# A change to a kernel

A Trainium2 kernel in raw Bass. Each change is traced through the code before it is run; then its result is given, and at the end why.

## The inputs

From the reference program:

~~~python
D_MODEL = 1024
BATCH = 1
SEQ = 256
DEPTH = 1
SSM_WIDTH = D_MODEL // 2
SSM_GROUP = 16
SSM_GROUPS = SSM_WIDTH // SSM_GROUP
SSM_STATE = 64
ATTN_HEAD_DIM = 64
ATTN_HEADS = D_MODEL // (2 * ATTN_HEAD_DIM)
ATTN_WIDTH = ATTN_HEADS * 2 * ATTN_HEAD_DIM
Q_BLOCK = 128
IN_WIDTH = SSM_WIDTH + 3 * ATTN_WIDTH + 2 * D_MODEL
N_EXPERTS = 32
TOP_K = 4
D_FF = D_MODEL
SWIGLU_ALPHA = 1.702
SWIGLU_LIMIT = 7.0
MOE_BLOCK = 256
NORM_EPS = 1e-5
kernel_name = "hybrid_s5_diffattn_moe_block"
_drawn_inputs = setup_inputs
def setup_inputs(seed: int = 0) -> dict:
    key = jax.random.key(seed)
    ks = jax.random.split(key, 32)
    L, D, G, H, P = DEPTH, D_MODEL, SSM_GROUPS, SSM_GROUP, SSM_STATE
    nrm = lambda k, shape, s: jax.random.normal(k, shape, jnp.float32) * s
    lam_im0 = jnp.pi * jnp.arange(P, dtype=jnp.float32)
    return {
        "x": nrm(ks[0], (BATCH, SEQ, D), 1.0),
        "norm1_gain": 1.0 + nrm(ks[1], (L, D), 0.01),
        "w_in": nrm(ks[2], (L, D, IN_WIDTH), D ** -0.5),
        "lambda_re": -0.5 + nrm(ks[3], (L, G, P), 0.01),
        "lambda_im": lam_im0 + nrm(ks[4], (L, G, P), 0.01),
        "log_dt": jax.random.uniform(ks[5], (L, G), jnp.float32, math.log(1e-3), math.log(1e-1)),
        "ssm_b_re": nrm(ks[6], (L, G, P, H), (2 * H) ** -0.5),
        "ssm_b_im": nrm(ks[7], (L, G, P, H), (2 * H) ** -0.5),
        "ssm_c_re": nrm(ks[8], (L, G, H, P), P ** -0.5),
        "ssm_c_im": nrm(ks[9], (L, G, H, P), P ** -0.5),
        "ssm_d": nrm(ks[10], (L, G, H), 1.0),
        "w_glu": nrm(ks[11], (L, SSM_WIDTH, SSM_WIDTH), SSM_WIDTH ** -0.5),
        "b_glu": nrm(ks[12], (L, SSM_WIDTH), 0.01),
        "q_norm_gain": 1.0 + nrm(ks[13], (L, ATTN_HEAD_DIM), 0.01),
        "k_norm_gain": 1.0 + nrm(ks[14], (L, ATTN_HEAD_DIM), 0.01),
        "lambda_q1": nrm(ks[15], (L, ATTN_HEAD_DIM), 0.1),
        "lambda_k1": nrm(ks[16], (L, ATTN_HEAD_DIM), 0.1),
        "lambda_q2": nrm(ks[17], (L, ATTN_HEAD_DIM), 0.1),
        "lambda_k2": nrm(ks[18], (L, ATTN_HEAD_DIM), 0.1),
        "subln_gain": 1.0 + nrm(ks[19], (L, 2 * ATTN_HEAD_DIM), 0.01),
        "w_proj_ssm": nrm(ks[20], (L, SSM_WIDTH, D), SSM_WIDTH ** -0.5),
        "w_proj_attn": nrm(ks[21], (L, ATTN_WIDTH, D), ATTN_WIDTH ** -0.5),
        "w_out": nrm(ks[22], (L, D, D), D ** -0.5),
        "norm2_gain": 1.0 + nrm(ks[23], (L, D), 0.01),
        "w_router": nrm(ks[24], (L, D, N_EXPERTS), D ** -0.5),
        "b_router": nrm(ks[25], (L, N_EXPERTS), 0.01),
        "w_exp1": nrm(ks[26], (L, N_EXPERTS, D, 2 * D_FF), D ** -0.5),
        "b_exp1": nrm(ks[27], (L, N_EXPERTS, 2 * D_FF), 0.01),
        "w_exp2": nrm(ks[28], (L, N_EXPERTS, D_FF, D), D_FF ** -0.5),
        "b_exp2": nrm(ks[29], (L, N_EXPERTS, D), 0.01),
    }
def setup_inputs(seed=0):
    import zlib
    import numpy as np
    out = dict(_drawn_inputs(seed))
    spreads = {}
    factors = {'lambda_re': 200.0,
     'b_glu': 75.297,
     'k_norm_gain': 3.075,
     'subln_gain': 8.316,
     'b_router': 2.964,
     'b_exp1': 8.0,
     'b_exp2': 50.081,
     'lambda_im': 31.248,
     'log_dt': 31.64,
     'ssm_b_re': 36.232,
     'ssm_b_im': 46.528,
     'ssm_c_re': 30.52,
     'ssm_c_im': 42.376,
     'norm2_gain': 3.179}
    for name, (base, spread) in spreads.items():
        noise = np.random.default_rng([zlib.crc32(name.encode()), seed]).standard_normal(out[name].shape)
        drawn = base * np.exp(spread * noise) if base else spread * noise
        out[name] = __import__('jax').numpy.asarray(drawn.astype(out[name].dtype))
    for name, factor in factors.items():
        out[name] = (out[name] * factor).astype(out[name].dtype)
    return out
~~~

## The kernel

This version passes the check below. Parts that the changes do not touch are left out, as marked.

~~~python
import math
from contextlib import ExitStack
import concourse.bass as bass
from concourse import mybir
ALU = mybir.AluOpType
ACT = mybir.ActivationFunctionType
AX = mybir.AxisListType
F32 = mybir.dt.float32
I32 = mybir.dt.int32
P = 128
D = 1024
S = 256
TT = S // P
KT = D // P
SW = 512
CT = SW // P
NST = 16
HEADS = 8
E = 32
FF = 1024
SLOT = 64
NB = E // 2
N = 512
EPS = 1e-5
LAMBDA_INIT = 0.8 - 0.6 * math.exp(-0.3 * 0)
# ... lines 26 to 32 left out
TWO_PI_2 = 0.0019350051879882812
TWO_PI_3 = 2 * math.pi - TWO_PI_1 - TWO_PI_2
# ... lines 35 to 40 stand in the diff
SSM_AT = {4 + j: j for j in range(NST)}
def hybrid_block(nc, t, out):
    x_d, w_in_d = t["x"], t["w_in"]
    ctx = ExitStack()
    with ctx:
        def sb(name, shape, dt=F32):
            return ctx.enter_context(nc.sbuf_tensor(name, shape, dt))
        def sem(name):
            return ctx.enter_context(nc.semaphore(name))
        bank01 = ctx.enter_context(nc.psum_tensor("bank01", [P, 2, N], F32))
        bank23 = ctx.enter_context(nc.psum_tensor("bank23", [P, 2, N], F32))
        bank = [bank01[:, 0, :], bank01[:, 1, :], bank23[:, 0, :], bank23[:, 1, :]]
# ... lines 53 to 59 stand in the diff
        qs = sb("qs", [P, 2048])
        zT = sb("zT", [P, CT, S])
        sg = sb("sg", [P, 2, TT, D])
        tmp = sb("tmp", [P, 3, 2, S])
        ident = sb("ident", [P, P])
        ones = sb("ones", [P, P])
        before = sb("before", [P, P])
        causal = sb("causal", [P, 3, P])
        iota = sb("iota", [P, 5 * SLOT])
        prow = sb("prow", [P, P])
        pcol = sb("pcol", [P, P])
        bT = sb("bT", [P, CT, 2, P])
# ... lines 72 to 76 left out
        ldt2 = sb("ldt2", [P, 2])
# ... lines 78 to 88 left out
        b_raw = att[:, 0:1024].rearrange("p (r j c) -> p r j c", r=2, j=NST)
        c_raw = att[:, 1024:2048].rearrange("p (r c n) -> p r c n", r=2, c=CT)
# ... lines 91 to 99 left out
        merged = uu[:, :].rearrange("p (t n) -> p t n", t=TT)
# ... lines 101 to 106 left out
        sq_x = sgf[:, 2048:4096].rearrange("p (t n) -> p t n", t=TT)
        turn_t = sgf[:, 0:4096].rearrange("p (a j n) -> p a j n", a=2, j=NST)
        glu_t = sgf[:, 0:1024]
        xT = zT[:, :, :].rearrange("p c n -> p (c n)").rearrange("p (k n) -> p k n", k=KT)
# ... lines 111 to 113 left out
        actT = sgf[:, 1024:2048].rearrange("p (f n) -> p f n", f=KT)
# ... lines 115 to 119 left out
        b1_rows = hT[:, :, :].rearrange("p k n -> p (k n)")
# ... lines 121 to 124 left out
        x_in = sem("x_in")
        prow_in = sem("prow_in")
        bc_in = sem("bc_in")
# ... lines 128 to 130 left out
        w1_in = [sem(f"w1_in{i}") for i in range(W1P)]
        w2_in = [sem(f"w2_in{i}") for i in range(W2P)]
        b1_in = sem("b1_in")
        out_in = sem("out_in")
        zeroed = sem("zeroed")
        consts = sem("consts")
        pool_step = sem("pool_step")
        turns_ready = sem("turns_ready")
        dve_step = sem("dve_step")
        act_step = sem("act_step")
        prow_ready = sem("prow_ready")
        x_sq = sem("x_sq")
        h_ready = sem("h_ready")
        pcol_ps = sem("pcol_ps")
        pcol_ready = sem("pcol_ready")
        hT_ps = sem("hT_ps")
        hT_dve = sem("hT_dve")
        hT_act = sem("hT_act")
        b_ps = sem("b_ps")
        c_ps = sem("c_ps")
        c_read = sem("c_read")
        bT_ready = sem("bT_ready")
        cT_ready = sem("cT_ready")
        sin_in = sem("sin_in")
        sin_ready = sem("sin_ready")
        turn_base = sem("turn_base")
        piece_used = sem("piece_used")
        chunk_read = sem("chunk_read")
# ... lines 159 to 188 left out
        gates_sig = sem("gates_sig")
        merged_s = sem("merged_s")
        mT_ps = sem("mT_ps")
        mT_ready = sem("mT_ready")
# ... lines 193 to 208 left out
        w1_used = sem("w1_used")
        w2_used = sem("w2_used")
# ... lines 211 to 214 left out
        hid_ps = sem("hid_ps")
# ... lines 216 to 230 left out
        ps_y = pair
# ... lines 232 to 234 left out
        x_ss, x_std, x_rs = col(0, 2), col(2, 2), col(4, 2)
# ... lines 236 to 243 left out
        sub_gain, half_pi, eps = col(157), col(158), col(159)
        names = ["ldt", "lr", "li", "k", "r", "q", "pw", "dt", "a", "em1", "mag", "th", "thk", "thr", "sh", "ch",
                 "cos", "sin", "vers", "nr", "ai", "den", "t1", "t2", "cr", "ci"]
        sm = {n: small[:, i, :] for i, n in enumerate(names)}
# ... lines 248 to 252 left out
        def stream_source(i):
            def cut(w, kh, n):
                return w[512 * kh:512 * kh + 512, N * n:N * n + N].rearrange("(k p) n -> p k n", p=P)
            if i < P_GLU:
                return cut(w_in_d[0], i % 2, i // 2)
            if i == P_GLU:
                return cut(t["w_glu"][0], 0, 0)
            if i < P_PATT:
# ... lines 261 to 278 stand in the diff
                sp.dma_start(ring[:, STREAM + i % 4, :].rearrange("p (k n) -> p k n", k=4),
                             stream_source(i)).then_inc(piece_in[i % 4], 16)
# ... lines 281 to 293 stand in the diff
            sp.wait_ge(oT_ps, 4)
            stream_piece(P_PATT)
# ... lines 296 to 336 stand in the diff
        @block.gpsimd
        def _(pool):
            n_step = [0]
            def step(ins):
                n_step[0] += 1
                ins.then_inc(pool_step, 1)
                pool.wait_ge(pool_step, n_step[0])
            nc.gpsimd.memset(prow[:, :], 0.0).then_inc(zeroed, 1)
            nc.gpsimd.memset(att[:, 0:2048], 0.0).then_inc(zeroed, 1)
            pool.wait_ge(zeroed, 2)
# ... lines 347 to 372 left out
            for half in range(2):
                js = slice(8 * half, 8 * half + 8)
                for n, pr, pi in ((64, "t1", "t2"), (128, "th", "thk")):
# ... lines 376 to 386 left out
                    else:
                        nc.gpsimd.tensor_tensor(turn[:, js, 1, n:2 * n], a, b, ALU.add).then_inc(turns_ready, 1)
# ... lines 389 to 412 stand in the diff
                act.wait_ge(hT_ps, b + 1)
# ... lines 414 to 428 stand in the diff
                else:
                    nc.scalar.activation(dst, ps, ACT.Identity, scale=gain).then_inc(t_read, 1)
            for c in range(7):
                act.wait_ge(piece_used, 2 * c + 2)
                ps = chunk_bank(c)
                if c == 0:
                    for tt in range(TT):
                        nc.scalar.copy(u_tok[:, tt, :], ps[:, tt, :]).then_inc(chunk_read, 1)
# ... lines 437 to 440 left out
                elif c < 5:
                    if c >= 2:
                        act.wait_ge(qk_ss, c - 1)
                    for tt in range(TT):
                        nc.scalar.activation(sq[:, tt, :], ps[:, tt, :], ACT.Square).then_inc(qk_sq, 1)
                    act.wait_ge(qk_ss, c)
                    nc.scalar.activation(n_std, n_ss, ACT.Sqrt, bias=eps,
                                         scale=1.0 / 64).then_inc(qk_std, 1)
                    dst, gain = (qT, QG) if c < 3 else (kT, KG)
                    for r in range(2):
                        h = 4 * ((c - 1) % 2) + 2 * r
                        act.wait_ge(t_ps, 2 * c + r + 1)
                        copy_t(dst[:, h:h + 2, :], (t_bank, y_bank)[r][:, :].rearrange("p (h n) -> p h n", h=2), pcol[:, gain:gain + 1])
                else:
                    for tt in range(TT):
# ... lines 456 to 461 stand in the diff
                    for qt in range(2):
                        cs = slice(0, 128) if qt == 0 else slice(128, 384)
# ... lines 464 to 478 stand in the diff
                act.wait_ge(aT_ps, h + 1)
                nc.scalar.copy(aT, t_bank[:, 0:384].rearrange("p (b n) -> p b n", b=3)).then_inc(aT_ready, 1)
                act.wait_ge(o_ps, h + 1)
                for qt in range(2):
                    ps = y_bank[:, 128 * qt:128 * qt + 128]
# ... lines 484 to 489 stand in the diff
            nc.scalar.activation(sgf[:, :], sgf[:, :], ACT.Sigmoid).then_inc(gates_sig, 1)
            for ct in range(CT):
                if ct < 2:
                    act.wait_ge(glu_ps, 1)
                else:
                    act.wait_ge(piece_used, P_GLU + 1)
                nc.scalar.activation(glu_g[:, S * ct:S * ct + S], pair[:, ct // 2, S * (ct % 2):S * (ct % 2) + S], ACT.Sigmoid,
                                     bias=pcol[:, BG + ct:BG + ct + 1]).then_inc(glu_sig, 1)
            act.wait_ge(sout_ready, 1)
            for b in range(4):
                act.wait_ge(oT_ps, b + 1)
                nc.scalar.activation(oT[:, 2 * b:2 * b + 2, :], bank[b][:, :].rearrange("p (h n) -> p h n", h=2), ACT.Identity,
                                     scale=sub_gain).then_inc(oT_ready, 1)
            for b in range(4):
                act.wait_ge(mT_ps, b + 1)
                nc.scalar.copy(hT[:, 2 * b:2 * b + 2, :],
                               bank[b][:, :].rearrange("p (h n) -> p h n", h=2)).then_inc(mT_ready, 1)
            def squares(n):
                act.wait_ge(x1_ready, 2 * n + 2)
# ... lines 509 to 514 stand in the diff
                    for kk in range(2):
# ... lines 516 to 523 stand in the diff
            for tt in range(TT):
                act.wait_ge(top_ready, tt + 1)
                nc.scalar.activation(route[:, 1, tt, :], route[:, 0, tt, :], ACT.Exp,
                                     bias=neg_top[:, tt:tt + 1]).then_inc(gexp, 1)
            act.wait_ge(gT_ps, 1)
            nc.scalar.copy(gateT[:, :], pair[0:E, 0, 0:S]).then_inc(gT_ready, 1)
            def block_work(i):
                for b in range(2):
                    act.wait_ge(g_ready, 2 * i + b + 1)
                    nc.scalar.activation(s_act[:, N * b:N * b + N], g_act[:, N * b:N * b + N], ACT.Sigmoid,
                                         scale=1.702).then_inc(sig_ready, 1)
                for b in range(2):
                    act.wait_ge(actT_ps, 2 * i + b + 1)
                    nc.scalar.copy(actT[:, 4 * b:4 * b + 4, :],
                                   ps_act[:, b, :].rearrange("p (f n) -> p f n", f=4)).then_inc(actT_ready, 1)
                act.wait_ge(put_ps, i + 1)
                act.wait_ge(comb_ps, 2 * i + 2)
                nc.scalar.copy(put, ps_put[:, 0:S]).then_inc(put_ready, 1)
                act.wait_ge(w2_used, (i + 1) * W2P)
                nc.scalar.copy(y_sb, ps_y[:, :, :].rearrange("p c n -> p (c n)")).then_inc(y_ready, 1)
# ... lines 544 to 552 left out
        def _(dve):
            V = nc.vector
            n_step = [0]
            def mark(ins):
                n_step[0] += 1
                ins.then_inc(dve_step, 1)
            def sync():
                dve.wait_ge(dve_step, n_step[0])
            def step(ins):
                mark(ins)
                sync()
            def mul(out, a, b):
# ... lines 565 to 570 stand in the diff
                V.tensor_scalar(h_tok[:, tt, :], x_acc[:, tt, :], x_rs[:, tt:tt + 1], None, ALU.mult).then_inc(h_ready, 1)
            dve.wait_ge(prow_in, 16 * 12)
            V.tensor_copy(prow[LDT:LDT + NST, :].rearrange("j (g p) -> j g p", g=2),
                          ldt2[LDT:LDT + NST, :].unsqueeze(2).to_broadcast([NST, 2, 64])).then_inc(prow_ready, 1)
# ... lines 575 to 586 stand in the diff
                step(V.tensor_scalar(sm["k"], sm["k"], MAGIC, -127.0, ALU.subtract, ALU.max))
# ... lines 588 to 603 left out
            step(V.scalar_tensor_tensor(sm["thr"], sm["thk"], -TWO_PI_1, sm["th"], ALU.mult, ALU.add))
            step(V.scalar_tensor_tensor(sm["thr"], sm["thk"], -TWO_PI_2, sm["thr"], ALU.mult, ALU.add))
            step(V.scalar_tensor_tensor(sm["thr"], sm["thk"], -TWO_PI_3, sm["thr"], ALU.mult, ALU.add))
            V.tensor_scalar(sm["thr"], sm["thr"], -3.14159, 3.14159, ALU.max, ALU.min).then_inc(sin_in, 1)
# ... lines 608 to 735 left out
            dve.wait_ge(act_step, 3)
# ... lines 737 to 743 stand in the diff
                        cs = slice(0, 128) if qt == 0 else slice(128, 384)
                        cf = causal[:, :, :].rearrange("p b n -> p (b n)")
                        ins = V.tensor_tensor_reduce(out=masked[:, m, cs], in0=pair[:, m, cs], in1=cf[:, cs], scale=1.0,
                                                     scalar=-3e38, op0=ALU.add, op1=ALU.max,
                                                     accum_out=s_max[:, 2 * m + qt:2 * m + qt + 1])
# ... lines 749 to 754 stand in the diff
                if h >= 1:
# ... lines 756 to 760 left out
                for qt in range(2):
# ... lines 762 to 767 stand in the diff
                    dve.wait_ge(y_read, 4)
# ... lines 769 to 775 left out
            for tt in range(TT):
                o3 = o_tok[:, tt, :].rearrange("p (h n) -> p h n", h=HEADS)
                mul(o3, o3, o_rs[:, 8 * tt:8 * tt + 8].unsqueeze(2).to_broadcast([P, HEADS, P])).then_inc(o_norm, 1)
            dve.wait_ge(glu_sig, 4)
            zf = zT[:, :, :].rearrange("p c n -> p (c n)")
            mul(zf, zf, glu_g).then_inc(sout_ready, 1)
# ... lines 782 to 797 stand in the diff
                    V.tensor_tensor(xs, xs, ps, ALU.add).then_inc(x1_ready, 1)
            dve.wait_ge(x1_sq, 4)
            V.tensor_tensor(x_ss, x1_parts[:, 0:2], x1_parts[:, 2:4], ALU.add).then_inc(x1_ss, 1)
# ... lines 801 to 877 left out
            def block_work(i, es, bases, first, last):
                if not last:
                    select(i + 1, (2 * i + 2, 2 * i + 3), (0, 0))
                if not is_first(i):
# ... lines 882 to 889 stand in the diff
                    V.tensor_scalar(ua, hid[:, :, :, 1], 7.0, -7.0, ALU.min, ALU.max).then_inc(hid_read, 1)
                for b in range(2):
                    cols = slice(N * b, N * b + N)
                    dve.wait_ge(g_ready, 2 * i + b + 1)
                    dve.wait_ge(hid_read, 2 * i + b + 1)
                    V.scalar_tensor_tensor(u_act[:, cols], u_act[:, cols], 1.0, g_act[:, cols], ALU.add,
                                           ALU.mult).then_inc(um_ready, 1)
                for b in range(2):
                    cols = slice(N * b, N * b + N)
                    dve.wait_ge(um_ready, 2 * i + b + 1)
                    dve.wait_ge(sig_ready, 2 * i + b + 1)
                    mul(u_act[:, cols], u_act[:, cols], s_act[:, cols]).then_inc(act_ready, 1)
                if not last:
                    take_x(i + 1)
                if not first:
                    add_block(i - 1, 0)
                    add_block(i - 1, 1)
# ... lines 907 to 950 left out
        def _(pe):
            T = nc.tensor
            pe.wait_ge(consts, 1)
            pe.wait_ge(h_ready, 2)
            for b in range(4):
                for k in (2 * b, 2 * b + 1):
                    for tt in range(TT):
# ... lines 958 to 976 stand in the diff
            def products(i, lhs, k0, outs, start, stop):
                w_ = piece(i)
                for tt in range(TT):
                    for k in range(4):
                        ins = T.matmul(outs[tt], lhs[:, k0 + k, P * tt:P * tt + P], w_[:, k, :], start=start and k == 0,
                                       stop=stop and k == 3)
                ins.then_inc(piece_used, 1)
# ... lines 984 to 992 stand in the diff
                    elif c > 6:
                        pe.wait_ge(chunk_read, 2 * (c - 4))
                ps = chunk_bank(c)
# ... lines 996 to 1005 left out
            def inputs(j):
                ct, jj = j // 4, j % 4
                if j >= 1:
# ... lines 1009 to 1014 stand in the diff
                ins.then_inc(bu_ps, 1)
            def outputs(j):
                ct, jj = j // 4, j % 4
# ... lines 1018 to 1020 left out
                if jj == 0 and ct >= 1:
                    pe.wait_ge(y_read, ct)
# ... lines 1023 to 1026 left out
            def ssm_slot(p):
                if p in SSM_AT:
                    j = SSM_AT[p]
# ... lines 1030 to 1039 stand in the diff
                    for ps, c0 in ((t_bank, 0), (y_bank, 2)):
                        for ct in (c0, c0 + 1):
# ... lines 1042 to 1100 left out
            pe.wait_ge(chunk_read, 14)
# ... lines 1102 to 1106 left out
                ins.then_inc(oT_ps, 1)
            pe.wait_ge(sout_ready, 1)
# ... lines 1109 to 1126 stand in the diff
                    for kk in range(2):
                        k = 4 * half + 2 * b + kk
                        for tt in range(TT):
                            ps = bank23[:, b, :] if half == 0 else (t_bank, y_bank)[b]
                            ins = T.transpose(ps[:, S * kk + P * tt:S * kk + P * tt + P], x_acc[:, tt, P * k:P * k + P],
                                              ident[:, :])
                    ins.then_inc(h2T_ps, 1)
            def router(half):
                pe.wait_ge(h2T_ready, 4 * half + 4)
                for tt in range(TT):
                    for k in range(4 * half, 4 * half + 4):
# ... lines 1138 to 1150 stand in the diff
            T.matmul(y_bank[:, 0:E], before[:, :], pick[:, 0, :], start=True, stop=True)
            T.matmul(y_bank[:, E:2 * E], ones[:, :], pick[:, 0, :], start=True, stop=False)
            T.matmul(y_bank[:, E:2 * E], before[:, :], pick[:, 1, :], start=False, stop=True)
            T.matmul(y_bank[:, 2 * E:3 * E], ones[:, :], pick[:, 0, :], start=True, stop=False)
            T.matmul(y_bank[:, 2 * E:3 * E], ones[:, :], pick[:, 1, :], start=False, stop=True).then_inc(rank_ps, 1)
# ... lines 1156 to 1167 left out
            def combine(i, tt):
# ... lines 1169 to 1175 left out
                for c in range(2):
                    ps = pair[:, c, :] if tt == 0 else ps_xg[c][:, :]
                    if bias:
                        ins = T.matmul(ps, gateT[:, P * tt:P * tt + P], b2_sb[:, N * c:N * c + N], start=True, stop=True)
                    else:
                        ins = T.matmul(ps, put[:, P * tt:P * tt + P], y_sb[:, N * c:N * c + N], start=True, stop=True)
# ... lines 1182 to 1188 stand in the diff
                    pe.wait_ge(hid_read, 2 * i)
                    pe.wait_ge(actT_ready, 2 * i)
# ... lines 1191 to 1210 stand in the diff
                    gather(i + 1)
                if not first:
# ... lines 1213 to 1232 left out
                for m in range(W2P):
                    if m % 2 == 0:
                        pe.wait_ge(actT_ready, 2 * i + m // 2 + 1)
                    pe.wait_ge(w2_in[m], (i + 1) * 32)
# ... lines 1237 to 1249 stand in the diff
            pe.wait_ge(table_ready, 1)
            extra = pe.value_load(table[0:1, 0:1], min_val=0, max_val=MAX_EXTRA // 2)
            with pe.If(extra > 0):
                with pe.Fori(0, extra) as j:
# ... lines 1254 to 1260 stand in the diff
        "ssm_d", "w_glu", "b_glu", "q_norm_gain", "k_norm_gain", "lambda_q1", "lambda_k1", "lambda_q2", "lambda_k2",
        "subln_gain", "w_proj_ssm", "w_proj_attn", "w_out", "norm2_gain", "w_router", "b_router", "w_exp1", "b_exp1",
# ... lines 1263 to 1278 left out
~~~

## The check

Each version is built for the chip and then run in the instruction-level simulator with its race detector on. The run must end, and the outputs must be finite and agree with the reference within bounds. A version can fail by a data race, a semaphore race, a deadlock, NaN or inf, wrong values, a read of memory that it has not written, or a refusal by the build. The simulator fills memory that was never written with NaN and refuses most reads of bytes that still belong to an earlier tile. The race detector takes semaphore waits and drains, with what follows from them, as order. Queue order serves between TensorE's matmuls and transposes, except in the row-tile case below; on another engine it does not order a compute instruction's write after an earlier compute instruction's read, whatever the distance. It also counts as data races, when nothing orders them, two engines on one PSUM bank and 32-partition quadrant, reads included; two matmuls from different row tiles of one tiling mode into one bank and quadrant; and two Pool instructions in which different Q7 cores both read or both write the same 16 partitions, the cores being counted from each operand's start partition. A wait on an engine's compute instruction covers its earlier compute instructions. Most reads of SBUF or PSUM bytes last written under another tensor's name are refused, padding included.

## Change 1, to the kernel above

~~~diff
--- before.py
+++ after.py
@@ -35,6 +35,7 @@
 NO_SLOT = 4 * SLOT
 MAX_EXTRA = 16
 W1P, W2P = 8, 4
+RING = 16
 STREAM = 12
 LRE, LIM, LDT, G1, BG, DS, SG, QG, KG, G2 = 0, 32, 64, 96, 104, 108, 112, 113, 114, 115
 P_GLU, P_PSSM, P_PATT, P_WOUT, N_PIECES = 22, 23, 25, 29, 33
@@ -53,7 +54,7 @@
         t_bank = ctx.enter_context(nc.psum_tensor("t_bank", [P, N], F32))
         y_bank = ctx.enter_context(nc.psum_tensor("y_bank", [P, N], F32))
         pair = ctx.enter_context(nc.psum_tensor("pair", [P, 2, N], F32))
-        ring = sb("ring", [P, 16, 2048])
+        ring = sb("ring", [P, RING, 2048])
         x_acc = sb("x_acc", [P, TT, D])
         hT = sb("hT", [P, KT, S])
         uu = sb("uu", [P, 2048])
@@ -261,18 +262,36 @@
                 return cut(t["w_proj_ssm"][0], 0, i - P_PSSM)
             if i < P_WOUT:
                 return cut(t["w_proj_attn"][0], (i - P_PATT) % 2, (i - P_PATT) // 2)
-            return cut(t["w_out"][0], (i - P_WOUT) % 2, (i - P_WOUT) // 2)
-        def w1_load(eng, e, k, x):
+            return cut(t["w_out"][0], (i - P_WOUT) // 2, (i - P_WOUT) % 2)
+        def w1_slot(odd, k, x):
+            return (2 * k + x + W1P * odd) % RING
+        def w2_slot(odd, m, x):
+            return 2 * m + x + W1P * odd
+        def w1_load(eng, e, k, x, odd):
             src = t["w_exp1"][0, bass.ds(e, 1), P * k:P * k + P, :].rearrange("e p n -> p (e n)")
-            eng.dma_start(ring[:, 2 * k + x, :], src).then_inc(w1_in[k], 16)
-        def w2_load(eng, e, m, x):
+            eng.dma_start(ring[:, w1_slot(odd, k, x), :], src).then_inc(w1_in[k], 16)
+        def w2_load(eng, e, m, x, odd):
             src = t["w_exp2"][0, bass.ds(e, 1), 2 * P * m:2 * P * m + 2 * P, :].rearrange("e (k p) n -> p (e k) n", p=P)
-            eng.dma_start(ring_w2(m, x), src).then_inc(w2_in[m], 16)
-        def ring_w2(m, x):
-            return ring[:, W1P + 2 * m + x, :].rearrange("p (k n) -> p k n", k=2)
+            eng.dma_start(ring_w2(m, x, odd), src).then_inc(w2_in[m], 16)
+        def ring_w2(m, x, odd):
+            return ring[:, w2_slot(odd, m, x), :].rearrange("p (k n) -> p k n", k=2)
+        prow_loads = [
+            (prow[LRE:LRE + NST, :], t["lambda_re"][0].rearrange("(j g) p -> j (g p)", g=2)),
+            (prow[LIM:LIM + NST, :], t["lambda_im"][0].rearrange("(j g) p -> j (g p)", g=2)),
+            (ldt2[LDT:LDT + NST, :], t["log_dt"][0].rearrange("(j g) -> j g", g=2)),
+            (prow[G1:G1 + KT, :], t["norm1_gain"][0].rearrange("(k p) -> k p", p=P)),
+            (prow[BG:BG + CT, :], t["b_glu"][0].rearrange("(k p) -> k p", p=P)),
+            (prow[DS:DS + CT, :], t["ssm_d"][0].rearrange("(c g) h -> c (g h)", c=CT)),
+            (prow[G2:G2 + KT, :], t["norm2_gain"][0].rearrange("(k p) -> k p", p=P)),
+            (prow[SG:SG + 1, :], t["subln_gain"]),
+        ] + [(prow[r:r + 1, 64 * m:64 * m + 64], t[name]) for r, name in ((QG, "q_norm_gain"), (KG, "k_norm_gain"))
+             for m in range(2)]
         @block.sync
         def _(sp):
             sp.dma_start(x_acc[:, :, :], x_d[0].rearrange("(t p) n -> p t n", p=P)).then_inc(x_in, 16)
+            sp.wait_ge(zeroed, 1)
+            for row, src in prow_loads[1::2]:
+                sp.dma_start(row, src).then_inc(prow_in, 16)
             def stream_piece(i):
                 if i >= 4:
                     sp.wait_ge(piece_used, i - 3)
@@ -281,13 +300,13 @@
             for i in range(5):
                 stream_piece(i)
             for x in range(2):
-                w1_load(sp, x, 0, x)
+                w1_load(sp, x, 0, x, 0)
             for i in range(5, P_PSSM):
                 stream_piece(i)
             sp.wait_ge(xs_ready, NST)
             for k in (4, 5):
                 for x in range(2):
-                    w1_load(sp, x, k, x)
+                    w1_load(sp, x, k, x, 0)
             sp.dma_start(b2_sb, t["b_exp2"][0]).then_inc(b2_in, 16)
             for i in range(P_PSSM, P_PATT):
                 stream_piece(i)
@@ -296,41 +315,44 @@
             stream_piece(P_PATT + 1)
             for k in (1, 2, 3):
                 for x in range(2):
-                    w1_load(sp, x, k, x)
+                    w1_load(sp, x, k, x, 0)
             for i in range(P_PATT + 2, N_PIECES):
                 stream_piece(i)
             for i, (k, x) in zip(range(P_WOUT, N_PIECES), ((6, 1), (7, 0), (7, 1), (6, 0))):
                 sp.wait_ge(piece_used, i + 1)
-                w1_load(sp, x, k, x)
+                w1_load(sp, x, k, x, 0)
             sp.wait_ge(logit_ps, 1)
             for x in range(2):
                 sp.dma_start(b1_rows[32 * x:32 * x + 1, :], t["b_exp1"][0, x:x + 1, :]).then_inc(b1_in, 16)
-            def load_w2(i, es):
+            def load_w2(i, es, odd):
                 for m in range(W2P):
-                    sp.wait_ge(w1_used, i * W1P + W1P // 2 + m + 1)
+                    sp.wait_ge(w1_used, i * W1P + m + 1)
                     for x in range(2):
-                        w2_load(sp, es[x], m, x)
-            def load_block(i, es):
+                        w2_load(sp, es[x], m, x, odd)
+            def load_block(i, es, odd, after_odd):
                 for k in range(W1P):
-                    if k < W1P // 2:
-                        sp.wait_ge(w1_used, (i - 1) * W1P + k + 1)
+                    if k < W1P // 2 and after_odd != odd:
+                        sp.wait_ge(w1_used, (i - 1) * W1P + W1P // 2 + k + 1)
                     else:
-                        sp.wait_ge(w2_used, (i - 1) * W2P + k - W1P // 2 + 1)
+                        sp.wait_ge(w2_used, (i - 1) * W2P + k % W2P + 1)
+                    if k == 0:
+                        for x in range(2):
+                            sp.dma_start(b1_rows[32 * x:32 * x + 1, :],
+                                         t["b_exp1"][0, bass.ds(es[x], 1), :]).then_inc(b1_in, 16)
                     for x in range(2):
-                        w1_load(sp, es[x], k, x)
-                sp.wait_ge(hid_ps, i)
-                for x in range(2):
-                    sp.dma_start(b1_rows[32 * x:32 * x + 1, :], t["b_exp1"][0, bass.ds(es[x], 1), :]).then_inc(b1_in, 16)
-                load_w2(i, es)
-            load_w2(0, (0, 1))
-            with sp.Fori(1, NB) as i:
-                load_block(i, (2 * i, 2 * i + 1))
+                        w1_load(sp, es[x], k, x, odd)
+                load_w2(i, es, odd)
+            load_w2(0, (0, 1), 0)
+            with sp.Fori(1, NB - 1, 2) as i:
+                load_block(i, (2 * i, 2 * i + 1), 1, 0)
+                load_block(i + 1, (2 * i + 2, 2 * i + 3), 0, 1)
+            load_block(NB - 1, (E - 2, E - 1), 1, 0)
             sp.wait_ge(table_ready, 1)
             extra = sp.value_load(table[0:1, 0:1], min_val=0, max_val=MAX_EXTRA // 2)
             with sp.If(extra > 0):
                 with sp.Fori(0, extra) as j:
                     es = [sp.value_load(table[0:1, bass.ds(2 * j + 2 + x, 1)], min_val=0, max_val=E - 1) for x in range(2)]
-                    load_block(j + NB, es)
+                    load_block(j + NB, es, 0, 0)
             sp.wait_ge(added, (extra + NB + 1) * 2)
             sp.dma_start(out[0].rearrange("(t p) n -> p t n", p=P), x_acc[:, :, :]).then_inc(out_in, 16)
             sp.wait_ge(out_in, 16)
@@ -389,24 +411,14 @@
         @block.scalar
         def _(act):
             act.wait_ge(zeroed, 1)
-            half = t["lambda_re"][0].rearrange("(j g) p -> j (g p)", g=2)
-            act.dma_start(prow[LRE:LRE + NST, :], half).then_inc(prow_in, 16)
-            act.dma_start(prow[LIM:LIM + NST, :], t["lambda_im"][0].rearrange("(j g) p -> j (g p)", g=2)).then_inc(prow_in, 16)
-            act.dma_start(ldt2[LDT:LDT + NST, :], t["log_dt"][0].rearrange("(j g) -> j g", g=2)).then_inc(prow_in, 16)
-            act.dma_start(prow[G1:G1 + KT, :], t["norm1_gain"][0].rearrange("(k p) -> k p", p=P)).then_inc(prow_in, 16)
-            act.dma_start(prow[BG:BG + CT, :], t["b_glu"][0].rearrange("(k p) -> k p", p=P)).then_inc(prow_in, 16)
-            act.dma_start(prow[DS:DS + CT, :], t["ssm_d"][0].rearrange("(c g) h -> c (g h)", c=CT)).then_inc(prow_in, 16)
-            act.dma_start(prow[SG:SG + 1, :], t["subln_gain"]).then_inc(prow_in, 16)
-            for r, name in ((QG, "q_norm_gain"), (KG, "k_norm_gain")):
-                for m in range(2):
-                    act.dma_start(prow[r:r + 1, 64 * m:64 * m + 64], t[name]).then_inc(prow_in, 16)
-            act.dma_start(prow[G2:G2 + KT, :], t["norm2_gain"][0].rearrange("(k p) -> k p", p=P)).then_inc(prow_in, 16)
+            for row, src in prow_loads[0::2]:
+                act.dma_start(row, src).then_inc(prow_in, 16)
+            act.wait_ge(dve_step, 2)
+            nc.scalar.activation(x_std, eps.to_broadcast([P, TT]), ACT.Sqrt).then_inc(act_step, 1)
             act.wait_ge(x_in, 16)
-            for tt in range(TT):
-                nc.scalar.activation(sq_x[:, tt, :], x_acc[:, tt, :], ACT.Square,
-                                     accum_out=x_ss[:, tt:tt + 1]).then_inc(act_step, 1)
+            nc.scalar.activation(sq_x[:, 0, :], x_acc[:, 0, :], ACT.Square, accum_out=x_ss[:, 0:1]).then_inc(act_step, 1)
             act.wait_ge(act_step, 2)
-            act.wait_ge(dve_step, 2)
+            act.wait_ge(dve_step, 3)
             nc.scalar.activation(x_std, x_ss, ACT.Sqrt, bias=eps, scale=1.0 / D).then_inc(x_sq, 1)
             for b in (1, 3):
                 act.wait_ge(pcol_ready, 1)
@@ -414,15 +426,15 @@
                 for k in (2 * b, 2 * b + 1):
                     nc.scalar.activation(hT[:, k, :], bank[b][:, 256 * (k % 2):256 * (k % 2) + 256], ACT.Identity,
                                          scale=pcol[:, G1 + k:G1 + k + 1]).then_inc(hT_act, 1)
+            act.wait_ge(sin_in, 1)
+            nc.scalar.activation(sm["sh"], sm["thr"], ACT.Sin, scale=0.5).then_inc(sin_ready, 1)
+            nc.scalar.activation(sm["ch"], sm["thr"], ACT.Sin, scale=0.5, bias=half_pi).then_inc(sin_ready, 1)
             act.wait_ge(b_ps, 2)
             for r in range(2):
-                nc.scalar.copy(bT[:, :, r, :], pair[:, r, :].rearrange("p (c n) -> p c n", c=CT)).then_inc(bT_ready, 1)
+                nc.scalar.copy(bT[:, :, r, :], bank23[:, r, :].rearrange("p (c n) -> p c n", c=CT)).then_inc(bT_ready, 1)
             for r, ps in enumerate((t_bank, y_bank)):
                 act.wait_ge(c_ps, r + 1)
                 nc.scalar.copy(cT[:, r, :, :], ps[:, :].rearrange("p (j n) -> p j n", j=NST)).then_inc(c_read, 1)
-            act.wait_ge(sin_in, 1)
-            nc.scalar.activation(sm["sh"], sm["thr"], ACT.Sin, scale=0.5).then_inc(sin_ready, 1)
-            nc.scalar.activation(sm["ch"], sm["thr"], ACT.Sin, scale=0.5, bias=half_pi).then_inc(sin_ready, 1)
             def copy_t(dst, ps, gain=None, view=None):
                 if gain is None:
                     nc.scalar.copy(dst, ps).then_inc(t_read, 1)
@@ -456,6 +468,10 @@
                         nc.scalar.copy(v_tok[:, tt, N * (c - 5):N * (c - 5) + N], ps[:, tt, :]).then_inc(chunk_read, 1)
             act.wait_ge(nmax, 1)
             nc.scalar.activation(lam_exp, lam_sum, ACT.Exp).then_inc(act_step, 1)
+            def gate_chunk(g):
+                act.wait_ge(piece_used, 2 * (7 + g) + 2)
+                for tt in range(TT):
+                    nc.scalar.copy(sg[:, g // 2, tt, N * (g % 2):N * (g % 2) + N], bank01[:, tt, :]).then_inc(chunk_read, 1)
             for h in range(HEADS):
                 act.wait_ge(nmax, h + 2)
                 for m in range(2):
@@ -464,15 +480,10 @@
                         i = 2 * m + qt
                         nc.scalar.activation(probs[:, m, cs], masked[:, m, cs], ACT.Exp, bias=n_bias[:, i:i + 1],
                                              scale=SCALE, accum_out=p_sum[:, i:i + 1]).then_inc(p_ready, 1)
-                if h % 2:
-                    c = 7 + h // 2
-                    g = h // 2
-                    act.wait_ge(piece_used, 2 * c + 2)
-                    if h == 1:
-                        act.wait_ge(turns_ready, 2)
-                    for tt in range(TT):
-                        nc.scalar.copy(sg[:, g // 2, tt, N * (g % 2):N * (g % 2) + N],
-                                       bank01[:, tt, :]).then_inc(chunk_read, 1)
+                if h == 1:
+                    act.wait_ge(turns_ready, 2)
+                if h % 2 and h < HEADS - 1:
+                    gate_chunk(h // 2)
                 if h == HEADS - 1:
                     act.wait_ge(gel_in, 1)
                     nc.scalar.activation(glu_g, glu_a, ACT.Sigmoid, scale=2 * 0.7978845608028654).then_inc(gel_sig, 1)
@@ -484,6 +495,7 @@
                     nc.scalar.activation(o_sq[:, qt, :], ps, ACT.Square,
                                          accum_out=o_ss[:, 8 * qt + h:8 * qt + h + 1]).then_inc(o_read, 1)
                     nc.scalar.copy(o_tok[:, qt, 128 * h:128 * h + 128], ps).then_inc(o_read, 1)
+            gate_chunk(HEADS // 2 - 1)
             act.wait_ge(o_read, 4 * HEADS)
             nc.scalar.activation(o_rs, o_ss, ACT.Sqrt, bias=eps, scale=1.0 / P).then_inc(o_std, 1)
             act.wait_ge(chunk_read, 12)
@@ -509,6 +521,7 @@
                 for tt in range(TT):
                     nc.scalar.activation(sg[:, 0, tt, N * n:N * n + N], x_acc[:, tt, N * n:N * n + N], ACT.Square,
                                          accum_out=x1_parts[:, 2 * n + tt:2 * n + tt + 1]).then_inc(x1_sq, 1)
+            squares(0)
             for half in range(2):
                 for b in range(2):
                     act.wait_ge(h2T_ps, 2 * half + b + 1)
@@ -516,8 +529,6 @@
                         k = 4 * half + 2 * b + kk
                         ps = (bank23[:, b, :] if half == 0 else (t_bank, y_bank)[b])[:, S * kk:S * kk + S]
                         nc.scalar.activation(hT[:, k, :], ps, ACT.Identity, scale=pcol[:, G2 + k:G2 + k + 1]).then_inc(h2T_ready, 1)
-                if half == 0:
-                    squares(0)
             squares(1)
             act.wait_ge(x1_ss, 1)
             nc.scalar.activation(x_std, x_ss, ACT.Sqrt, bias=eps, scale=1.0 / D).then_inc(x1_std, 1)
@@ -565,6 +576,9 @@
                 return V.tensor_tensor(out, a, b, ALU.mult)
             mark(V.memset(half_pi, math.pi / 2))
             step(V.memset(eps, EPS))
+            dve.wait_ge(x_in, 16)
+            mark(V.tensor_tensor_reduce(out=sq_x[:, 1, :], in0=x_acc[:, 1, :], in1=x_acc[:, 1, :], scale=1.0, scalar=0.0,
+                                        op0=ALU.mult, op1=ALU.add, accum_out=x_ss[:, 1:2]))
             dve.wait_ge(x_sq, 1)
             step(V.reciprocal(x_rs, x_std))
             for tt in range(TT):
@@ -575,12 +589,12 @@
             dve.wait_ge(pcol_ps, 1)
             V.tensor_copy(pcol[:, :], t_bank[:, 0:P]).then_inc(pcol_ready, 1)
             dve.wait_ge(pcol_ready, 1)
-            step(V.tensor_scalar(sub_gain, pcol[:, SG:SG + 1], 1.0 - LAMBDA_INIT, None, ALU.mult))
             for b in (0, 2):
                 dve.wait_ge(hT_ps, b + 1)
                 for k in (2 * b, 2 * b + 1):
                     V.tensor_scalar(hT[:, k, :], bank[b][:, S * (k % 2):S * (k % 2) + S], pcol[:, G1 + k:G1 + k + 1], None,
                                     ALU.mult).then_inc(hT_dve, 1)
+            step(V.tensor_scalar(sub_gain, pcol[:, SG:SG + 1], 1.0 - LAMBDA_INIT, None, ALU.mult))
             def exponential(x):
                 step(V.tensor_scalar(sm[x], sm[x], -100.0, 88.0, ALU.max, ALU.min))
                 step(V.tensor_scalar(sm["k"], sm[x], LOG2E, MAGIC, ALU.mult, ALU.add))
@@ -737,7 +751,7 @@
             step(V.tensor_tensor(neg_lam, lam_exp[:, 1:2], lam_exp[:, 0:1], ALU.subtract))
             step(V.tensor_scalar(neg_lam, neg_lam, LAMBDA_INIT, None, ALU.subtract))
             yf = yT.rearrange("p c n -> p (c n)")
-            for h in range(HEADS):
+            def maxima(h):
                 dve.wait_ge(s_ps, h + 1)
                 for m in range(2):
                     for qt in range(2):
@@ -749,6 +763,8 @@
                         ins.then_inc(s_read, 1)
                 dve.wait_ge(s_read, 4 * h + 4)
                 V.tensor_scalar(n_bias, s_max, -SCALE, None, ALU.mult).then_inc(nmax, 1)
+            maxima(0)
+            for h in range(HEADS):
                 dve.wait_ge(p_ready, 4 * h + 4)
                 step(V.reciprocal(p_rs, p_sum))
                 step(V.tensor_scalar(p_c1, p_rs[:, 2:4], neg_lam, None, ALU.mult))
@@ -762,6 +778,8 @@
                     cs = slice(0, 128) if qt == 0 else slice(128, 384)
                     V.scalar_tensor_tensor(a_mix[:, cs], probs[:, 0, cs], p_rs[:, qt:qt + 1], a_mix[:, cs], ALU.mult,
                                            ALU.add).then_inc(a_ready, 1)
+                if h + 1 < HEADS:
+                    maxima(h + 1)
                 ssm_slot(14 + h)
                 if h == HEADS - 2:
                     ssm_out(3)
@@ -782,16 +800,18 @@
             dve.wait_ge(gates_sig, 1)
             for a, first in ((0, P_PSSM), (1, P_PATT)):
                 for n in range(2):
+                    cols = slice(N * n, N * n + N)
                     dve.wait_ge(piece_used, first + (a + 1) * (n + 1))
                     for tt in range(TT):
-                        g = sg[:, a, tt, N * n:N * n + N]
-                        ins = mul(g, g, bank[2 * n + tt])
-                        ins.then_inc(merged_s, 1)
-            dve.wait_ge(merged_s, 8)
-            for tt in range(TT):
-                V.tensor_tensor(merged[:, tt, :], sg[:, 0, tt, :], sg[:, 1, tt, :], ALU.add).then_inc(merged_s, 1)
+                        g = sg[:, a, tt, cols]
+                        mul(g, g, bank[2 * n + tt]).then_inc(merged_s, 1)
+                    if a == 1:
+                        dve.wait_ge(merged_s, 6 + 4 * n)
+                        for tt in range(TT):
+                            V.tensor_tensor(merged[:, tt, cols], sg[:, 0, tt, cols], sg[:, 1, tt, cols],
+                                            ALU.add).then_inc(merged_s, 1)
             for n in range(2):
-                dve.wait_ge(piece_used, P_WOUT + 2 * (n + 1))
+                dve.wait_ge(piece_used, P_WOUT + 3 + n)
                 for tt in range(TT):
                     ps = (pair, bank01)[n][:, tt, :]
                     xs = x_acc[:, tt, N * n:N * n + N]
@@ -882,8 +902,11 @@
                     dve.wait_ge(put_ps, i)
                 for tt, cols, at, rank, g in slot_columns(es, bases):
                     V.tensor_scalar(sel_g[:, tt, cols], at, rank, g, ALU.is_equal, ALU.mult).then_inc(selg_ready, 1)
-                dve.wait_ge(hid_ps, i + 1)
                 for b in range(2):
+                    if b == 0:
+                        dve.wait_ge(hid_ps, i + 1)
+                    else:
+                        dve.wait_ge(w1_used, (i + 1) * W1P)
                     hid = (bank01, bank23)[b][:, :, :].rearrange("p b (n w) -> p b n w", w=2)
                     ga, ua = (v[:, N * b:N * b + N].rearrange("p (b n) -> p b n", b=2) for v in (g_act, u_act))
                     V.tensor_scalar(ga, hid[:, :, :, 0], 7.0, None, ALU.min).then_inc(g_ready, 1)
@@ -958,19 +981,21 @@
                         ins = T.transpose(bank[b][:, S * (k % 2) + P * tt:S * (k % 2) + P * tt + P],
                                           h_tok[:, tt, P * k:P * k + P], ident[:, :])
                 ins.then_inc(hT_ps, 1)
-            pe.wait_ge(prow_ready, 1)
-            T.transpose(t_bank[:, 0:P], prow[:, :], ident[:, :]).then_inc(pcol_ps, 1)
-            pe.wait_ge(bc_in, 16 * 20)
-            for r in range(2):
-                for ct in range(CT):
-                    ins = T.transpose(pair[:, r, P * ct:P * ct + P],
-                                      b_raw[:, r, 4 * ct:4 * ct + 4, :].rearrange("p j c -> p (j c)"), ident[:, :])
-                ins.then_inc(b_ps, 1)
-            pe.wait_ge(pcol_ready, 1)
-            for r, ps in enumerate((t_bank, y_bank)):
-                for ct in range(CT):
-                    ins = T.transpose(ps[:, P * ct:P * ct + P], c_raw[:, r, ct, :], ident[:, :])
-                ins.then_inc(c_ps, 1)
+                if b == 1:
+                    pe.wait_ge(prow_ready, 1)
+                    T.transpose(t_bank[:, 0:P], prow[:, :], ident[:, :]).then_inc(pcol_ps, 1)
+            def ssm_matrices():
+                pe.wait_ge(bc_in, 16 * 20)
+                for r in range(2):
+                    for ct in range(CT):
+                        ins = T.transpose(bank23[:, r, P * ct:P * ct + P],
+                                          b_raw[:, r, 4 * ct:4 * ct + 4, :].rearrange("p j c -> p (j c)"), ident[:, :])
+                    ins.then_inc(b_ps, 1)
+                pe.wait_ge(pcol_ready, 1)
+                for r, ps in enumerate((t_bank, y_bank)):
+                    for ct in range(CT):
+                        ins = T.transpose(ps[:, P * ct:P * ct + P], c_raw[:, r, ct, :], ident[:, :])
+                    ins.then_inc(c_ps, 1)
             def piece(i):
                 pe.wait_ge(piece_in[i % 4], 16 * (i // 4 + 1))
                 return ring[:, STREAM + i % 4, :].rearrange("p (k n) -> p k n", k=4)
@@ -984,9 +1009,7 @@
             def in_piece(i):
                 c = i // 2
                 if i % 2 == 0:
-                    if c == 1:
-                        pe.wait_ge(bT_ready, 2)
-                    elif c == 2:
+                    if c == 2:
                         pe.wait_ge(chunk_read, 2)
                     elif c in (3, 4, 5, 6):
                         pe.wait_ge(qk_n, 2 * (c - 2))
@@ -1009,6 +1032,7 @@
                     pe.wait_ge(bu_read, j)
                 else:
                     pe.wait_ge(t_read, 2)
+                    pe.wait_ge(bT_ready, 2)
                 for r in range(2):
                     ins = T.matmul(bu_bank[:, S * r:S * r + S], bT[32 * jj:32 * jj + 32, ct, r, :],
                                    uT[32 * jj:32 * jj + 32, ct, :], start=True, stop=True, tile_position=(32 * jj, 0))
@@ -1030,10 +1054,13 @@
                     inputs(j)
                     if j >= 2:
                         outputs(j - 2)
-            pe.wait_ge(hT_dve, 4)
-            pe.wait_ge(hT_act, 4)
             for p in range(14):
+                if p < 2:
+                    pe.wait_ge(hT_dve, 2 * p + 2)
+                    pe.wait_ge(hT_act, 2 * p + 2)
                 in_piece(p)
+                if p == 1:
+                    ssm_matrices()
                 if p == 2:
                     pe.wait_ge(chunk_read, 2)
                     pe.wait_ge(c_read, 2)
@@ -1109,18 +1136,27 @@
             pe.wait_ge(oT_ready, 4)
             for n in range(2):
                 products(P_PSSM + n, zT, 0, bank[2 * n:2 * n + 2], True, True)
+            def turn_merged(half):
+                pe.wait_ge(merged_s, 4 * half + 8)
+                for b in (2 * half, 2 * half + 1):
+                    for k in (2 * b, 2 * b + 1):
+                        for tt in range(TT):
+                            ins = T.transpose(bank[b][:, S * (k % 2) + P * tt:S * (k % 2) + P * tt + P],
+                                              merged[:, tt, P * k:P * k + P], ident[:, :])
+                    ins.then_inc(mT_ps, 1)
             for n in range(2):
                 pe.wait_ge(merged_s, 2 * n + 2)
                 for kh in range(2):
                     products(P_PATT + 2 * n + kh, oT, 4 * kh, bank[2 * n:2 * n + 2], kh == 0, kh == 1)
-            pe.wait_ge(merged_s, 10)
-            for b in range(4):
-                for k in (2 * b, 2 * b + 1):
-                    for tt in range(TT):
-                        ins = T.transpose(bank[b][:, S * (k % 2) + P * tt:S * (k % 2) + P * tt + P],
-                                          merged[:, tt, P * k:P * k + P], ident[:, :])
-                ins.then_inc(mT_ps, 1)
-            pe.wait_ge(mT_ready, 4)
+                    if (n, kh) == (1, 0):
+                        turn_merged(0)
+            for kh in range(2):
+                pe.wait_ge(mT_ready, 2 * kh + 2)
+                for n in range(2):
+                    products(P_WOUT + 2 * kh + n, hT, 4 * kh, [(pair, bank01)[n][:, tt, :] for tt in range(TT)], kh == 0,
+                             kh == 1)
+                    if (kh, n) == (0, 0):
+                        turn_merged(1)
             def turn_x1(half):
                 pe.wait_ge(x1_ready, 2 * half + 2)
                 for b in range(2):
@@ -1138,13 +1174,9 @@
                         ins = T.matmul(pair[:, tt, 0:E], hT[:, k, P * tt:P * tt + P], w_r[:, k, :], start=(k == 0),
                                        stop=(k == KT - 1))
                 return ins
-            for n in range(2):
-                for kh in range(2):
-                    products(P_WOUT + 2 * n + kh, hT, 4 * kh, [(pair, bank01)[n][:, tt, :] for tt in range(TT)], kh == 0, kh == 1)
-                    if (n, kh) == (1, 0):
-                        turn_x1(0)
+            turn_x1(0)
+            turn_x1(1)
             router(0)
-            turn_x1(1)
             router(1).then_inc(logit_ps, 1)
             pe.wait_ge(picked, 1)
             pick = route[:, 5, :, :]
@@ -1182,7 +1214,7 @@
                 ins.then_inc(comb_ps, 1)
             pe.wait_ge(h2_ready, 2)
             gather(0)
-            def block_work(i, first, last):
+            def block_work(i, odd, first, last):
                 later = not is_first(i)
                 pe.wait_ge(xT_ready, 2 * i + 2)
                 if later:
@@ -1191,20 +1223,21 @@
                     pe.wait_ge(put_ready, i)
                 hid = [bank01[:, 0, :], bank01[:, 1, :], bank23[:, 0, :], bank23[:, 1, :]]
                 halves = [slice(0, SLOT), slice(SLOT, 2 * SLOT)]
+                pe.wait_ge(b1_in, (i + 1) * 32)
+                for n in range(4):
+                    for x, h in enumerate(halves):
+                        row = slice(32 * x, 32 * x + 1)
+                        T.matmul(hid[n][h, :], ones[row, 0:SLOT], b1_rows[row, N * n:N * n + N], start=True, stop=False,
+                                 tile_position=(32 * x, SLOT * x))
                 for k in range(W1P):
                     pe.wait_ge(w1_in[k], (i + 1) * 32)
                     for n in range(4):
                         for x, h in enumerate(halves):
-                            ins = T.matmul(hid[n][h, :], xT[:, k, h], ring[:, 2 * k + x, N * n:N * n + N], start=(k == 0),
-                                           stop=False)
+                            ins = T.matmul(hid[n][h, :], xT[:, k, h], ring[:, w1_slot(odd, k, x), N * n:N * n + N],
+                                           start=False, stop=(k == W1P - 1))
+                        if k == W1P - 1 and n == 1:
+                            ins.then_inc(hid_ps, 1)
                     ins.then_inc(w1_used, 1)
-                pe.wait_ge(b1_in, (i + 1) * 32)
-                for n in range(4):
-                    for x, h in enumerate(halves):
-                        row = slice(32 * x, 32 * x + 1)
-                        ins = T.matmul(hid[n][h, :], ones[row, 0:SLOT], b1_rows[row, N * n:N * n + N], start=False, stop=True,
-                                       tile_position=(32 * x, SLOT * x))
-                ins.then_inc(hid_ps, 1)
                 if not last:
                     if later:
                         pe.wait_ge(added, 2 * i)
@@ -1237,13 +1270,14 @@
                     for f in (2 * m, 2 * m + 1):
                         for c in range(2):
                             for x, h in enumerate(halves):
-                                ins = T.matmul(ps_y[h, c, :], actT[:, f, h], ring_w2(m, x)[:, f % 2, N * c:N * c + N],
+                                ins = T.matmul(ps_y[h, c, :], actT[:, f, h], ring_w2(m, x, odd)[:, f % 2, N * c:N * c + N],
                                                start=(f == 0), stop=(f == KT - 1))
                     ins.then_inc(w2_used, 1)
-            block_work(0, False, False)
-            with pe.Fori(1, NB - 1) as i:
-                block_work(i, False, False)
-            block_work(NB - 1, False, True)
+            block_work(0, 0, False, False)
+            with pe.Fori(1, NB - 1, 2) as i:
+                block_work(i, 1, False, False)
+                block_work(i + 1, 0, False, False)
+            block_work(NB - 1, 1, False, True)
             combine(NB - 1, 0)
             pe.wait_ge(added, 2 * NB)
             combine(NB - 1, 1)
@@ -1254,7 +1288,7 @@
                     i = j + NB
                     pe.wait_ge(added, 2 * i + 2)
                     gather(i)
-                    block_work(i, True, True)
+                    block_work(i, 0, True, True)
                     combine(i, 0)
                     combine(i, 1)
 _INS = ["x", "norm1_gain", "w_in", "lambda_re", "lambda_im", "log_dt", "ssm_b_re", "ssm_b_im", "ssm_c_re", "ssm_c_im",
~~~

### Trace

**Step 1. Hunks in order.**
- Constants: `RING = 16`; `ring` has the same shape.
- `stream_source`: the w_out pieces are ordered kh-major.
- `w1_slot`, `w2_slot`: block parity picks the ring slots.
- `prow_loads`: twelve loads split between SP and ACT, on `prow_in`.
- SP loads: new waits on `w1_used`/`w2_used`, `b1_rows` loaded early, loop step 2.
- ACT start: a warm-up Sqrt into `x_std`; one Square moves to DVE (`x_ss[:, 1:2]`, `sq_x[:, 1, :]`).
- ACT: Sin moves ahead of the bT/cT copies; bT is read from `bank23`.
- ACT heads: `gate_chunk`, whose last call sits after the head loop.
- ACT tail: `squares(0)` moves before the h2T copies.
- DVE: `maxima(h)` runs one head ahead; `merged` goes by halves; `hid` is read by halves.
- PE: `ssm_matrices` after piece 1, `turn_merged`, `products` kh-major, bias matmuls first, `odd`.

**Step 2. Do the ring slots collide?** Even block: w1 k takes 2k+x, slots 0..15. Its w2 m takes 2m+x, slots 0..7, after `w1_used >= i * W1P + m + 1`, which is exactly k=m. Odd block: w1 k=0..3 takes 8..15 and k=4..7 takes 0..7. Slot 8+2k held the even block's k+4, and `(i - 1) * W1P + W1P // 2 + k + 1` covers it. Slots 0..7 held w2 m=k-4, and `k % W2P + 1` covers it. Loop trips i=1,3,..,13 handle blocks 1..14; block 15 is odd. The first extra block passes `0, 0` after an odd one, so every k waits on `w2_used`, which for k=0..3 is stronger than needed. Slots agree on SP and PE.

**Step 3. Bias rows.** Block i's `b1_rows` DMA follows `w1_used` for k=4 of block i-1 (or its w2), and that follows the bias matmuls in PE order. PE waits `b1_in >= (i + 1) * 32`, and the next two loads cannot be issued before that wait has passed. Output: x=0 writes partitions 0..63, x=1 writes 64..127, so the row tiles use different quadrants. `start=True` clears only those, and the k matmuls accumulate with `start=False`. This agrees with the zero region as the PSUM page of the Trainium skill gives it.

**Step 4. `hid_ps` at k=7, n=1.** Banks 0 and 1 are finished then. DVE's b=0 reads `bank01` while PE writes `bank23`; b=1 waits `w1_used >= (i + 1) * W1P`. `take_x(i + 1)` comes after both, so xT is safe.

**Step 5. Start of ACT and DVE.** `dve_step`: half_pi 1, eps 2, reduce 3. ACT waits 2 before reading eps and 3 before reading `x_ss`. `act_step`: warm-up 1, Square 2, awaited before `x_std` is rewritten; lam_exp makes 3, as DVE expects. `prow_in` gets 6 + 6 = 12 increments of 16, matching `16 * 12`. The SP loads wait `zeroed >= 1`. All closed.

**Step 6. `ssm_matrices` in `bank23`.** The hT reads of banks 2 and 3 end with `hT_dve 4` and `hT_act 4`, both awaited at p=1. `inputs(0)` now waits `bT_ready 2` for the bT data. `chunk_bank` is left out; the old c==1 wait on `bT_ready` suggests `pair` there, which is now unused beforehand. ACT's Sin now precedes `b_ps`; DVE lines 588 to 603 are left out, and no printed line makes `sin_in` depend on a bT or cT copy.

**Step 7. `maxima(h + 1)`.** It overwrites `masked` and `n_bias` after `p_ready >= 4 * h + 4`, so ACT has finished with them. ACT's next exp into `probs` needs `nmax`, which follows the a_mix reads of head h. PE's order of scores is left out.

**Step 8. `gate_chunk(3)` after the loop.** Old order at h=7: the two copies into `sg` came before that head's `o_read` increments, so `act.wait_ge(o_read, 4 * HEADS)` covered them. New order: the head loop ends with `o_read` at 32, then

`nc.scalar.copy(sg[:, g // 2, tt, ...], bank01[:, tt, :]).then_inc(chunk_read, 1)`

for tt=0,1, then `wait_ge(o_read, 32)`, the Sqrt into `o_rs`, `act.wait_ge(chunk_read, 12)`, and `nc.scalar.activation(sgf[:, :], sgf[:, :], ACT.Sigmoid)`.

Does 12 include the last copies? c=0 gives 2, c=5 and 6 give 4 more, making 6. Gates 0, 1 and 2 at h=1, 3 and 5 make 8, 10 and 12. Gate 3 makes 13 and 14. PE's own `chunk_read, 14` confirms the total. So 12 is met by gate 2.

**Step 9. Does something else order it?** Every `o_read` increment now precedes gate 3 in the program, so that wait covers nothing later. The `piece_used` wait lies before the copies. The Sqrt's `o_std` is not awaited by ACT before the Sigmoid. Hence the Sigmoid reads and rewrites `sg[:, 1, :, 512:1024]` with no wait on the two copies that wrote it. The VectorE page of the Trainium skill reports, as an aside, a ScalarE accumulator output read stale as the next op's scale without a semaphore. The check counts waits and drains, with what follows from them, as order, and between compute instructions it grants queue order only to TensorE's matmuls and transposes, except in the row-tile case. The conflict exists on every schedule.

**Step 10. Remaining places.** `merged_s` runs 2, 4, 6, 8, 10, 12; `turn_merged` waits 8 and 12, and DVE waits 6 and 10. DVE's `P_WOUT + 3 + n` gives 32 and 33, the ends of kh=1 for n=0 and n=1. `bank01` is rewritten after `mT_ready 2`; `bank23` by `turn_x1(0)` after `mT_ready 4`. `squares(0)` needs only `x1_ready 2`. These hold.

**Step 11. Weighing.** The ring parity, bias order and merged halves are closed by their waits. One fault is left: the last gate copies and the Sigmoid over `sgf`, separated only by `chunk_read, 12`. The forecast is a data race in SBUF between ACT instructions. The remaining doubt is whether the detector accepts ScalarE queue order for a read after a write two instructions back.

Verdict before the run: it fails with a data race (chance of passing: 10 in 100).

### Result

The version failed with a data race.

~~~text
RaceCondition: Single-core race (core 0)
READ(sg) without proper synchronization with prior op WRITE(sg) which is Activation instruction #128, but this READ is only synchronized with Activation instructions through #127.
Prior Instruction I-1077 : ACT TensorCopy wait:S[piece_used]>=22 out=[dt.float32@sg_set+2560:[[4096, 128], [1, 512]]] in=[dt.float32@bank01_set:[[1024, 128], [1, 512]]]  update:S[chunk_read]++1
Current Instruction I-1082 : ACT Activation wait:S[chunk_read]>=12 out=[dt.float32@sg_set:[[4096, 128], [1, 4096]]] in=[dt.float32@sg_set:[[4096, 128], [1, 4096]], 0, 1, 0] func=ActivationFunctionType.Sigmoid  update:S[gates_sig]++1
~~~

## Trying a fix

Steps 8 and 9 found it. The WRITE, ACT I-1077 (`piece_used` >= 22), is a copy of `gate_chunk(3)`, as 2 * (7 + 3) + 2 = 22. The READ, Sigmoid I-1082, waits `chunk_read` >= 12, which gate 2 already meets. A wait for 14 takes in both last copies.

~~~diff
--- before.py
+++ after.py
@@ -499,5 +499,5 @@
             act.wait_ge(o_read, 4 * HEADS)
             nc.scalar.activation(o_rs, o_ss, ACT.Sqrt, bias=eps, scale=1.0 / P).then_inc(o_std, 1)
-            act.wait_ge(chunk_read, 12)
+            act.wait_ge(chunk_read, 14)
             nc.scalar.activation(sgf[:, :], sgf[:, :], ACT.Sigmoid).then_inc(gates_sig, 1)
             for ct in range(CT):
~~~

Counts run 2 for c=0, 4 for c=5 and 6, and 8 for the four gates: 14 in all, so the new wait covers both copies before the Sigmoid. Both increments precede it on ACT, and PE already awaits 14, so no deadlock is added. The remaining risk is a second fault in the later merged halves, block loop or left-out lines that the first report hid; the printed waits there recount well. Chance of passing: 80 in 100.

The patched version passed the check.

The pass confirms that the wait for 14 closes the race and that no other hunk raises a fault in the check with it; no hunk was tested alone, and the patched version was not run on a chip. The patch cures the fault. It gives up no part of the change and only holds the Sigmoid for the two copies whose bytes it reads.

## Why change 1 failed

The rule is the check's: waits and drains, with what follows from them, give order, and between compute instructions queue order serves only TensorE's matmuls and transposes, except in the row-tile case, so an ACT compute read after an ACT compute write needs a drain, or a wait that counts the write or a later ACT compute instruction, directly or through another engine's wait. In the passing kernel the gate 3 copies stood inside head 7, before its `o_read` increments, so `act.wait_ge(o_read, 4 * HEADS)` covered them although `chunk_read` 12 did not.

Chip, not run: the VectorE page of the Trainium skill reports stale same-engine reads but mostly measures VectorE. Here a Sqrt intervenes, and the ScalarE page times a DRAIN at each table-set switch, so harm is unclear.

The trace in hindsight. The forecast was right. Steps 8 and 9 decided it, and they hold. Step 6 leaned on a guess about `chunk_bank` and on left-out DVE lines; step 7 left the order of scores open. The message settles step 11's doubt: the detector does not accept ScalarE queue order for this read after a write. The pass of the patched version, which differs only in the 14, shows that the other hunks together raise no fault in the check.

To carry over. When a block of writes moves past the semaphore increments that used to cover it, recount every later wait, on the same engine or another, that guards an access to those bytes, and see whether it counts the moved writes or a later compute instruction of their engine.
